# A change to a kernel

A Trainium2 kernel in raw Bass. Each change is traced through the code before it is run; then its result is given, and at the end why.

## The inputs

From the reference program:

~~~python
D_MODEL = 2048
BATCH = 1
SEQ = 256
DEPTH = 1
DEC_BATCH = 8
DEC_SEQ = 8
PAST_LEN = 256
PAGE_SIZE = 128
HEAD_DIM = 128
NSA_HEADS = 8
NSA_KV_HEADS = 2
NSA_GROUP = NSA_HEADS // NSA_KV_HEADS
CMP_LEN = 32
CMP_STRIDE = 16
SEL_BLOCK = 64
SEL_TOP_N = 16
WINDOW = 512
FORCE_BONUS = 1.0e4
MOBA_HEADS = 4
MOBA_BLOCK = 256
MOBA_TOP_K = 3
MEM_HEADS = 4
N_MEM = 256
NSA_Q_BLOCK = 64
MOBA_Q_BLOCK = 32
NSA_WIDTH = NSA_HEADS * HEAD_DIM
NSA_KV_WIDTH = NSA_KV_HEADS * HEAD_DIM
MOBA_WIDTH = MOBA_HEADS * HEAD_DIM
MEM_WIDTH = MEM_HEADS * HEAD_DIM
N_BRANCH = 3
IN_SPLITS = (NSA_WIDTH, 2 * NSA_KV_WIDTH, 2 * NSA_KV_WIDTH, 2 * NSA_KV_WIDTH, 3 * NSA_HEADS, NSA_WIDTH,
             MOBA_WIDTH, 2 * MOBA_WIDTH, MOBA_WIDTH, MEM_WIDTH, MEM_WIDTH, N_BRANCH * D_MODEL)
IN_WIDTH = sum(IN_SPLITS)
RMS_EPS = 1e-6
NEG_INF = -1e30
kernel_name = 'hybrid_nsa_moba_memory_step'
_drawn_inputs = setup_inputs
def setup_inputs(seed: int = 0) -> dict:
    key = jax.random.key(seed)
    ks = jax.random.split(key, 24)
    f32 = jnp.float32
    n_pages = PAST_LEN // PAGE_SIZE
    n_pool = (5 * DEC_BATCH * n_pages + 3) // 4
    win_rows = min(WINDOW, PAST_LEN)
    def nrm(k, shape, scale):
        return jax.random.normal(k, shape, f32) * scale
    page_table = jax.random.permutation(ks[0], n_pool)[:DEC_BATCH * n_pages].reshape(DEC_BATCH, n_pages).astype(jnp.int32)
    return {
        'x_prompt': nrm(ks[1], (BATCH, SEQ, D_MODEL), 1.0),
        'x_sample': nrm(ks[2], (DEC_BATCH, DEC_SEQ, D_MODEL), 1.0),
        'cache_cmp_kv': nrm(ks[3], (DEPTH, n_pool, PAGE_SIZE, 2, NSA_KV_HEADS, HEAD_DIM), 1.0),
        'cache_sel_kv': nrm(ks[4], (DEPTH, n_pool, PAGE_SIZE, 2, NSA_KV_HEADS, HEAD_DIM), 1.0),
        'cache_moba_kv': nrm(ks[5], (DEPTH, n_pool, PAGE_SIZE, 2, MOBA_HEADS, HEAD_DIM), 1.0),
        'cache_win_kv': nrm(ks[6], (DEPTH, DEC_BATCH, win_rows, 2, NSA_KV_HEADS, HEAD_DIM), 1.0),
        'cache_mem_kv': nrm(ks[7], (DEPTH, DEC_BATCH, N_MEM, 2, MEM_HEADS, HEAD_DIM), 1.0),
        'page_table': page_table,
        'mem_prompt': nrm(ks[8], (BATCH, N_MEM, D_MODEL), 1.0),
        'norm_g': 1.0 + nrm(ks[9], (DEPTH, D_MODEL), 0.1),
        'w_in': nrm(ks[10], (DEPTH, D_MODEL, IN_WIDTH), D_MODEL ** -0.5),
        'phi_pos': nrm(ks[11], (DEPTH, 2, CMP_LEN, HEAD_DIM), 0.1),
        'phi_w1': nrm(ks[12], (DEPTH, 2, CMP_LEN, HEAD_DIM, HEAD_DIM), (CMP_LEN * HEAD_DIM) ** -0.5),
        'phi_w2': nrm(ks[13], (DEPTH, 2, HEAD_DIM, HEAD_DIM), HEAD_DIM ** -0.5),
        'mem_norm_g': 1.0 + nrm(ks[14], (DEPTH, D_MODEL), 0.1),
        'w_mem_kv': nrm(ks[15], (DEPTH, D_MODEL, 2 * MEM_WIDTH), D_MODEL ** -0.5),
        'w_br_nsa': nrm(ks[16], (DEPTH, NSA_WIDTH, D_MODEL), NSA_WIDTH ** -0.5),
        'w_br_moba': nrm(ks[17], (DEPTH, MOBA_WIDTH, D_MODEL), MOBA_WIDTH ** -0.5),
        'w_br_mem': nrm(ks[18], (DEPTH, MEM_WIDTH, D_MODEL), MEM_WIDTH ** -0.5),
        'w_out': nrm(ks[19], (DEPTH, D_MODEL, D_MODEL), D_MODEL ** -0.5),
        'final_norm_g': 1.0 + nrm(ks[20], (D_MODEL,), 0.1),
    }
def setup_inputs(seed=0):
    import zlib
    import numpy as np
    out = dict(_drawn_inputs(seed))
    spreads = {}
    factors = {'phi_pos': 5.805}
    for name, (base, spread) in spreads.items():
        noise = np.random.default_rng([zlib.crc32(name.encode()), seed]).standard_normal(out[name].shape)
        drawn = base * np.exp(spread * noise) if base else spread * noise
        out[name] = jnp.asarray(drawn.astype(out[name].dtype))
    for name, factor in factors.items():
        out[name] = (out[name] * factor).astype(out[name].dtype)
    return out
~~~

## The kernel

This version passes the check below. Parts that the changes do not touch are left out, as marked.

~~~python
import numpy as np
import concourse.bass as bass
from concourse import mybir
from contextlib import ExitStack
P = 128
D_MODEL, SEQ, DEC_BATCH, DEC_SEQ, PAST, PAGE = 2048, 256, 8, 8, 256, 128
HD, NSA_H, GROUPS, MOBA_H, MEM_H, N_MEM = 128, 8, 2, 4, 4, 256
REP = NSA_H // GROUPS
CMP_LEN, CMP_STRIDE = 32, 16
N_CMP = SEQ // CMP_STRIDE - 1
EPS = 1e-6
NEG = -1e30
KB = D_MODEL // P
N_SMP = DEC_BATCH * DEC_SEQ
TOK = SEQ + N_SMP
HEADS = NSA_H + MOBA_H + MEM_H
PAGES = PAST // PAGE
KEYS_S = PAST + DEC_SEQ
SEQS = DEC_BATCH + 1
SCALE = HD ** -0.5
W_CMP, W_SEL, W_WIN, W_GN = 1024, 1536, 2048, 2560
W_ZN, W_QB, W_KB, W_ZB, W_QM, W_ZM, W_GM = 2584, 3608, 4120, 5144, 5656, 6168, 6680
# ... lines 23 to 28 stand in the diff
ALU = mybir.AluOpType
ACT = mybir.ActivationFunctionType
AX = mybir.AxisListType.X
class Chain:
    def __init__(self, eng, sem):
        self.eng, self.sem, self.n, self.reg, self.per, self.at = eng, sem, 0, None, 0, 0
    def loop(self, reg, per):
        self.reg, self.per, self.at = reg, per, 0
# ... lines 37 to 39 left out
        self.reg, self.at = None, 0
    def add(self, ins):
        self.at += 1
        ins.then_inc(self.sem, 1)
        return self.n + self.at if self.reg is None else self.reg * self.per + (self.n + self.at)
    def wait(self, mark):
        self.eng.wait_ge(self.sem, mark)
    def link(self, ins):
        self.wait(self.add(ins))
    def settle(self):
        self.n, self.at = self.n + self.at, 0
def build(nc, A):
    ctx = ExitStack()
    with ctx:
        def sem(name):
            return ctx.enter_context(nc.semaphore(name))
        BASE = 16512
        LIMIT = 229344
        ctx.enter_context(nc.sbuf_tensor("arena", [P, (LIMIT - BASE) // 4 - 64], f32))
        top = [BASE]
        def at(name, shape, dt, offset):
            size = 4 * int(np.prod(shape[1:]))
            assert offset % 32 == 0 and offset + size <= LIMIT - 64, (name, offset, size)
            return nc.alloc_sbuf_tensor_at(name, shape, dt, offset=offset)
        def fixed(name, shape, dt=f32):
            t = at(name, shape, dt, top[0])
            top[0] += -(-4 * int(np.prod(shape[1:])) // 32) * 32
            return t
        raw = fixed("raw", [P, 2, KB, P])
        w_hi = fixed("w_hi", [P, 2, KB, P], f32r)
        w_lo = fixed("w_lo", [P, 2, KB, P], f32r)
        h_hi = fixed("h_hi", [P, KB, TOK], f32r)
        h_lo = fixed("h_lo", [P, KB, TOK], f32r)
        ident = fixed("ident", [P, P])
        ones = fixed("ones", [P, P])
        gains = fixed("gains", [P, 3, KB])
# ... lines 76 to 85 left out
        st = fixed("st", [P, 16])
# ... lines 87 to 94 left out
        F = top[0]
        Z_, O_, Q_, K_, V_, G_ = F, F + 20480, F + 40960, F + 61440, F + 81920, F + 94208
        x_t = at("x_t", [P, KB, TOK], f32, Z_)
# ... lines 98 to 111 left out
        inv_m = at("inv_m", [P, N_MEM], f32, G_ + 7168)
        w_gn = at("w_gn", [P, KB, NGP], f32, G_ + 8192)
        fold = at("fold", [P, NGP], f32, G_ + 10240)
        hx = at("hx", [P, 2, 288], f32, G_ + 7168)
        he = at("he", [P, 2, 288], f32, G_ + 9472)
        z_t = at("z_t", [P, HEADS, TOK], f32, Z_)
        o_t = at("o_t", [P, HEADS, TOK], f32, O_)
# ... lines 119 to 126 stand in the diff
        p_x = fixed("p_x", [P, 2, SEQ])
        assert top[0] <= K_ + 4 * 4 * TOK
        top[0] = G_ + 4608
        pt_ab = fixed("pt_ab", [P, 2, 512])
        pt_x = fixed("pt_x", [P, 2, SEQ])
        vc_g = fixed("vc_g", [P, P])
        z_tmp = fixed("z_tmp", [P, TOK])
        p_c = at("p_c", [P, 2, P], f32, Z_ + 15 * 4 * TOK)
        top[0] = K_
# ... lines 136 to 143 left out
        top[0] = V_
# ... lines 145 to 149 left out
        top[0] = G_
# ... lines 151 to 156 left out
        top[0] = G_ + 4608
        vs_new = fixed("vs_new", [P, 8 * P])
        ptb = [fixed(f"ptb{n}", [P, 3, P]) for n in range(2)]
        top[0] = used_up
        oz = fixed("oz", [P, 2, TOK])
        g12 = fixed("g12", [P, 2, 2, TOK])
        assert top[0] <= F
# ... lines 164 to 175 stand in the diff
        vnew_dram = nc.dram_tensor("vnew_scratch", [N_SMP, 8 * P], f32, kind="Internal").ap()
        def two(name):
            return [sem(f"{name}{u}") for u in range(2)]
        raw_ready, hi_ready, lo_ready, mm_done, w_free = [two(n) for n in ("raw_ready", "hi_ready", "lo_ready", "mm_done", "w_free")]
        v_out, g12_rdy = two("v_out"), two("g12_rdy")
        m_in, x_in, raw0_in, raw1_in = [[sem(f"{name}{n}") for n in range(4)] for name in ("m_in", "x_in", "raw0_in", "raw1_in")]
        v_raw_in = [sem(f"v_raw_in{n}") for n in range(4)]
        v_hi_rdy, v_lo_rdy = sem("v_hi_rdy"), sem("v_lo_rdy")
        (gains_in, ones_rdy, wg0_rdy, hi1_rdy, lo1_rdy, x_squared, m_squared, x_summed, m_summed, ss_done, rms_v, rms_r, hi_x, lo_x, hi_m, lo_m, gn_in, gn_rdy, gn_done, gn_copied,
         consts_in, g_turned, g_tanh, g_rows, pages_in, cmp_in, pos_in, own_cmp, hid_x, hid_e, hid_rdy, kc_done,
         kc_rdy, v_turned, v_rows_rdy, kv_out, gate_wr, gate_rd, vnew_wr, win_wr) = [sem(n) for n in (
             "gains_in ones_rdy wg0_rdy hi1_rdy lo1_rdy x_squared m_squared x_summed m_summed ss_done rms_v rms_r hi_x lo_x hi_m lo_m gn_in gn_rdy gn_done gn_copied "
             "consts_in g_turned g_tanh g_rows pages_in cmp_in pos_in own_cmp hid_x hid_e hid_rdy kc_done "
             "kc_rdy v_turned v_rows_rdy kv_out gate_wr gate_rd vnew_wr win_wr").split()]
        (s_ready, vc_rdy, max_rdy, exp_done, p_ready, pt_ready, pt_copied, o_ready, o_copied, z_rdy, z_tanh, z_done, g0_rdy,
         smp_saved, pt_win_copied) = [sem(n) for n in ("s_ready vc_rdy max_rdy exp_done p_ready pt_ready pt_copied o_ready "
                                        "o_copied z_rdy z_tanh z_done g0_rdy smp_saved pt_win_copied").split()]
        (b_staged, kt_in, vs_in, bs_ready, bvc_rdy, bmax_rdy, bexp_done, bp_ready, bpt_ready, bpt_copied, brow_ready,
# ... lines 194 to 205 stand in the diff
            flat = p_x[:].rearrange("p q n -> p (q n)")
            if i >= MOBA_H:
                return p_x[:, q, :]
            return flat[:, P:3 * P] if q else flat[:, 0:P]
        @block.sync
        def _(sp):
            def weight_tile(u, j):
                sp.wait_ge(lo_ready[u], j + 1)
# ... lines 214 to 220 left out
            def memory_rows(n):
                sp.dma_start(m_t[:, 4 * n:4 * n + 4, :], A["m_t"][:, 4 * n:4 * n + 4, :]).then_inc(m_in[n], 16)
            def page_of(b, n):
                return sp.value_load(pages[0:1, b * PAGES + n:b * PAGES + n + 1], min_val=0, max_val=A["n_pool"] - 1)
            def compression_page(b, n):
                page = page_of(b, n)
                for c in range(2):
                    sp.dma_start(cmp_t[:, c, 2 * b:2 * b + 2, n * PAGE:(n + 1) * PAGE],
                                 A["cmp_pages"][bass.ds(page, 1), c, :, :, :].rearrange("a p g r -> p (a g) r")).then_inc(cmp_in, 16)
            for u in range(2):
                sp.sem_inc(raw_ready[u], 16)
            sp.dma_start(gains[:], A["gains"]).then_inc(gains_in, 16)
            for n in range(4):
                sp.dma_start(raw[:, 0, 4 * n:4 * n + 4, :].rearrange("p k c -> p (k c)"),
                             A["stream"][0, :, 4 * n * P:(4 * n + 4) * P]).then_inc(raw0_in[n], 16)
# ... lines 236 to 268 left out
            def load_values(b):
                for n in range(PAGES):
                    page = page_of(b, n)
                    sp.dma_start(vs_sel[:, n, :], A["sel_v"][bass.ds(page, 1)].rearrange("a p c -> p (a c)")).then_inc(vs_in, 16)
                    sp.dma_start(vs_moba[:, n, :], A["moba_v"][bass.ds(page, 1)].rearrange("a p c -> p (a c)")).then_inc(vs_in, 16)
                sp.dma_start(vs_win[:], A["win_v"][b].rearrange("n p c -> p n c")).then_inc(vs_in, 16)
                sp.dma_start(vs_mem[:], A["mem_v"][b].rearrange("n p c -> p n c")).then_inc(vs_in, 16)
                sp.dma_start(vs_new[0:DEC_SEQ, :], vnew_dram[b * DEC_SEQ:(b + 1) * DEC_SEQ, :]).then_inc(vs_in, 16)
            for i in range(NSA_H):
                weight_tile(1, J_Z + i + 1)
                if i == NSA_H - 1:
                    sp.wait_ge(o_ready, NSA_H)
                    sp.wait_ge(vnew_wr, 16)
                    sp.wait_ge(new_zero, 1)
                    load_values(0)
                weight_tile(0, J_Z + i + 2)
                if i == NSA_H - 2:
                    sp.wait_ge(s_ready, 3 * NSA_H)
                    sp.wait_ge(kv_out, 32)
                    sp.wait_ge(smp_saved, 2)
                    load_keys(0)
                if i == NSA_H - 1:
                    sp.wait_ge(bs_ready, 3)
                    load_keys(1)
            for b in range(DEC_BATCH):
                weight_tile(1, J_G0 + b + 1)
                if b + 1 < DEC_BATCH:
                    sp.wait_ge(brow_ready, b + 1)
                    load_values(b + 1)
                weight_tile(0, J_G0 + b + 2)
                if b + 2 < DEC_BATCH:
                    sp.wait_ge(bs_ready, 3 * (b + 2))
# ... lines 301 to 311 stand in the diff
                pool.sem_inc(v_out[u], 16)
            pool.dma_start(w_gn[:], A["w_gn"]).then_inc(gn_in, 16)
            pool.dma_start(fold[:], A["fold"]).then_inc(gn_in, 16)
            pool.wait_ge(mm_done[1], 4)
            pool.dma_start(pages[:], A["page_table"]).then_inc(pages_in, 16)
            for dst, name in ((w_phi2, "phi_w2"), (dist, "dist"), (mask_cmp, "mask_cmp"),
                              (vis_cmp, "vis_cmp"), (slopes, "slopes"), (ident, "ident")):
                pool.dma_start(dst[:], A[name]).then_inc(consts_in, 16)
# ... lines 320 to 332 left out
            for u in range(2):
                pool.wait_ge(mm_done[u], J_MEM + 5)
            pool.dma_start(cmp_t[:, :, 2 * SEQS, :], A["phi_pos"]).then_inc(pos_in, 16)
            for u in range(2):
                pool.wait_ge(w_free[u], J_CMP + 2 + 1)
            pool.dma_start(A["mem_out"][0:4].rearrange("t p c -> p t c"), kv_t[:, 12:16, 0:N_MEM]).then_inc(kv_out, 16)
            pool.dma_start(A["kv_out"][0:12].rearrange("t p c -> p t c"), kv_t[:, 0:12, :]).then_inc(kv_out, 16)
            for u in range(2):
                pool.wait_ge(w_free[u], J_V + 1)
            nc.gpsimd.tensor_copy(q_smp[:].rearrange("p b h t -> p h b t"), q_t[:, :, SEQ:TOK].rearrange("p h (b t) -> p h b t", t=DEC_SEQ)).then_inc(smp_saved, 1)
            nc.gpsimd.tensor_copy(k_smp[:], kv_t[:, 4:12, SEQ:TOK]).then_inc(smp_saved, 1)
# ... lines 344 to 346 left out
            for dst, name in ((bias_nsa, "bias_nsa"), (bias_moba, "bias_moba")):
                pool.dma_start(dst[:], A[name]).then_inc(bias_in, 16)
# ... lines 349 to 351 left out
            for b in range(DEC_BATCH):
# ... lines 353 to 355 left out
                nc.gpsimd.tensor_copy(kt_nsa[:, :, PAST:KEYS_S], k_smp[:, 0:4, cols]).then_inc(b_staged, 1)
                nc.gpsimd.tensor_copy(kt_moba[:, :, PAST:KEYS_S], k_smp[:, 4:8, cols]).then_inc(b_staged, 1)
                nc.gpsimd.tensor_copy(qb_pad[:, :, 0:DEC_SEQ], q_smp[:, b, NSA_H:HEADS, :]).then_inc(b_staged, 1)
                if b == 0:
                    pool.wait_ge(o_ready, NSA_H)
                    nc.gpsimd.memset(vs_new[:], 0.0).then_inc(new_zero, 1)
            for n in range(DEC_BATCH):
                pool.wait_ge(mm_done[1], J_MRG + 2 * n + 2)
# ... lines 364 to 382 stand in the diff
                pool.wait_ge(v_out[u], 16 * 7)
        @block.scalar
        def _(act):
            def split_hi(u, j):
                act.wait_ge(raw_ready[u], j * 16 + 16)
                act.wait_ge(mm_done[u], j + 1)
                nc.scalar.activation(w_hi[:, u], raw[:, u], ACT.Copy).then_inc(hi_ready[u], 1)
            act.sem_inc(v_rows_rdy, 2)
            for n in range(4):
                act.dma_start(x_t[:, 4 * n:4 * n + 2, :], A["x_t"][:, 4 * n:4 * n + 2, :]).then_inc(x_in[n], 16)
            for n in range(4):
                act.dma_start(raw[:, 1, 4 * n:4 * n + 4, :].rearrange("p k c -> p (k c)"),
                              A["stream"][1, :, 4 * n * P:(4 * n + 4) * P]).then_inc(raw1_in[n], 16)
            def high_part(hi, x, gain, n, done):
                for kb in range(4 * n, 4 * n + 4):
                    nc.scalar.activation(hi[:, kb, :], x[:, kb, :], ACT.Identity, scale=gains[:, gain, kb:kb + 1]).then_inc(done, 1)
            def square(sq, x, n, done):
                nc.scalar.activation(sq[:, 4 * n:4 * n + 4], x[:, 4 * n:4 * n + 4], ACT.Square).then_inc(done, 1)
# ... lines 401 to 406 left out
            for n in range(4):
                act.wait_ge(raw1_in[n], 16)
                nc.scalar.activation(w_hi[:, 1, 4 * n:4 * n + 4], raw[:, 1, 4 * n:4 * n + 4], ACT.Copy).then_inc(hi1_rdy, 1)
# ... lines 410 to 496 left out
            def sample_exps(b):
                act.wait_ge(bmax_rdy, b * 3 + 1)
                nc.scalar.activation(pb_nsa[:, 0:KEYS_S], pb_nsa[:, 0:KEYS_S], ACT.Exp, bias=nmx[:, 0:1], accum_out=sums[:, 0:1]).then_inc(bexp_done, 1)
                nc.scalar.activation(pb_nsa[0:64, 288:288 + N_CMP], S0[0:64, 272:272 + N_CMP], ACT.Exp, bias=nmx[0:64, 1:2],
                                     accum_out=sums[0:64, 1:2]).then_inc(bexp_done, 1)
# ... lines 502 to 527 left out
            def gate0_tile(u, b):
                split_hi(u, b + (J_G0 + 1))
                act.wait_ge(w_free[u], b + (J_G0 + 2))
                nc.scalar.activation(g0_t[:, b * 2 + u, :], g0_t[:, b * 2 + u, :], ACT.Tanh, scale=0.5).then_inc(g0_rdy, 1)
            for b in range(DEC_BATCH):
# ... lines 533 to 536 left out
                nc.scalar.activation(o_win[:], OB[:, 64:P], ACT.Copy).then_inc(bo_copied, 1)
                nc.scalar.activation(o_t[:, NSA_H:HEADS, SEQ + b * DEC_SEQ:SEQ + (b + 1) * DEC_SEQ],
                                     OB[:, P:3 * P].rearrange("p (h t) -> p h t", t=32)[:, :, 0:DEC_SEQ], ACT.Copy).then_inc(bo_copied, 1)
                gate0_tile(1, b)
            def oz_high(h0, h1):
                for h in range(h0, h1):
                    act.wait_ge(oz_rdy, h + 1)
                    nc.scalar.activation(oz_hi[:, h, :], oz[:, h % 2, :], ACT.Copy).then_inc(oz_hi_rdy, 1)
            oz_high(0, 4)
            for k in range(KB // 2):
                for br in range(2):
                    for u in range(2):
                        split_hi(u, k * 3 + (J_MRG + br + 1))
                        act.wait_ge(w_free[u], k * 3 + (J_MRG + br + 2))
                        nc.scalar.activation(g12[:, u, br, :], g12[:, u, br, :], ACT.Tanh, scale=0.5).then_inc(g12_rdy[u], 1)
                        if k == 0 and br * 2 + u < 3:
                            oz_high(4 + 4 * (br * 2 + u), 8 + 4 * (br * 2 + u))
                for u in range(2):
# ... lines 555 to 565 stand in the diff
            def split_lo(u, j):
                dve.wait_ge(hi_ready[u], j + 1)
                nc.vector.tensor_tensor(w_lo[:, u], raw[:, u], w_hi[:, u].bitcast(f32), ALU.subtract).then_inc(lo_ready[u], 1)
            for u in range(2):
                dve.sem_inc(lo_ready[u], 1)
                dve.sem_inc(w_free[u], 1)
            dve.sem_inc(hi_ready[0], 1)
            dve.sem_inc(lo_ready[0], 1)
            dve.sem_inc(mrg_lo_rdy, 1)
            nc.vector.memset(ones[:], 1.0).then_inc(ones_rdy, 1)
            def root_input(n, total, v_sem):
                nc.vector.tensor_scalar(rt[:, 0, 0:n], total, 1.0 / D_MODEL, EPS, ALU.mult, ALU.add).then_inc(v_sem, 1)
            def inverse_root(n, out, r_sem, count):
                v, t, y = rt[:, 0, 0:n], rt[:, 1, 0:n], out[:, 0:n]
                dve.wait_ge(r_sem, count)
# ... lines 581 to 585 left out
            def low_part(lo, x, hi, gain, n, ready, done):
                for kb in range(4 * n, 4 * n + 4):
                    dve.wait_ge(ready, kb + 1)
                    nc.vector.scalar_tensor_tensor(lo[:, kb, :], x[:, kb, :], gains[:, gain, kb:kb + 1], hi[:, kb, :].bitcast(f32),
                                                   ALU.mult, ALU.subtract).then_inc(done, 1)
            def key_tile(n, bk, j):
                dve.wait_ge(mm_done[n % 2], j + 2)
                nc.vector.tensor_tensor(kv_t[:, 4 + n, :], bk[:, 0:TOK], inv[:], ALU.mult).then_inc(w_free[n % 2], 1)
# ... lines 594 to 677 left out
            for k in range(2):
                for u in range(2):
# ... lines 680 to 682 left out
                    rows = kv_t[:, 2 * k + u, 0:SEQ].rearrange("p (g n s) -> p g s n", g=PAGES, s=CMP_STRIDE)
# ... lines 684 to 697 left out
            def hidden_in(c):
                bk = (S0, S1)[c]
# ... lines 700 to 817 left out
            def z_gated(u, i):
                slot = z_t[:, i * 2 + u, :]
# ... lines 820 to 864 left out
            def oz_split(h0, h1):
                for h in range(h0, h1, 2):
                    for u in range(2):
                        if h:
                            dve.wait_ge(oz_lo_rdy, h + u - 1)
                        nc.vector.scalar_tensor_tensor(oz[:, u, :], o_t[:, h + u, :], 0.5, z_t[:, h + u, :], ALU.mult,
                                                       ALU.mult).then_inc(oz_rdy, 1)
                    for u in range(2):
                        dve.wait_ge(oz_hi_rdy, h + u + 1)
                        nc.vector.tensor_tensor(oz_lo[:, h + u, :], oz[:, u, :], oz_hi[:, h + u, :].bitcast(f32),
                                                ALU.subtract).then_inc(oz_lo_rdy, 1)
            dve.wait_ge(o_copied, NSA_H)
            dve.wait_ge(bo_copied, 3 * DEC_BATCH)
            oz_split(0, 4)
            for k in range(KB // 2):
                for br in range(2):
                    for u in range(2):
                        dve.wait_ge(mm_done[u], k * 3 + (J_MRG + br + 2))
                        nc.vector.tensor_tensor(g12[:, u, br, :], W[u][:, 0:TOK], inv[:], ALU.mult).then_inc(w_free[u], 1)
# ... lines 884 to 886 left out
                for u in range(2):
                    banks = ((S0, S1, S2), (P0, P1, OB))[u]
                    dve.wait_ge(mm_done[u], k * 3 + (J_MRG + 4))
                    dve.wait_ge(g0_rdy, KB)
                    dve.wait_ge(g12_rdy[u], k * 2 + 2)
                    dve.wait_ge(mrg_lo_rdy, k * 2 + (u + 1))
                    nc.vector.scalar_tensor_tensor(bt[:, 0, :], g0_t[:, k * 2 + u, :], 1.0, banks[0][:, 0:TOK], ALU.add, ALU.mult)
                    ch.link(nc.vector.scalar_tensor_tensor(bt[:, 1, :], g12[:, u, 0, :], 1.0, banks[1][:, 0:TOK], ALU.add, ALU.mult))
                    nc.vector.scalar_tensor_tensor(bt[:, 2, :], g12[:, u, 1, :], 1.0, banks[2][:, 0:TOK], ALU.add,
                                                   ALU.mult).then_inc(w_free[u], 1)
                    ch.link(nc.vector.tensor_tensor(bt[:, 0, :], bt[:, 0, :], bt[:, 1, :], ALU.add))
                    dve.wait_ge(w_free[u], k * 3 + (J_MRG + 4))
# ... lines 899 to 939 stand in the diff
                pe.sem_inc(mm_done[u], 1)
            def part(u, j, hi, lo, n, kbs, out=None, first=0, last=KB - 1, spare=False):
                if kbs[0] == 0:
                    pe.wait_ge(lo_ready[u], j + 2)
                    if not spare:
                        pe.wait_ge(w_free[u], j + 1)
                out = W[u] if out is None else out
                for kb in kbs:
                    nc.tensor.matmul(out[:, 0:n], w_hi[:, u, kb, :], hi[:, kb, :], start=(kb == first), stop=False)
                    nc.tensor.matmul(out[:, 0:n], w_hi[:, u, kb, :], lo[:, kb, :], start=False, stop=False)
                    mm = nc.tensor.matmul(out[:, 0:n], w_lo[:, u, kb, :], hi[:, kb, :], start=False, stop=(kb == last))
                if kbs[-1] == KB - 1:
                    mm.then_inc(mm_done[u], 1)
            ALL, PART_A, PART_B, PART_C = range(KB), range(0, 5), range(5, 10), range(10, KB)
# ... lines 954 to 961 left out
            for kb in range(KB):
                if kb % 4 == 0:
                    pe.wait_ge(x_in[kb // 4], 32)
                    pe.wait_ge(wg0_rdy, kb // 4 + 1)
                mm = nc.tensor.matmul(W[0][:, 0:TOK], raw[:, 0, kb, :], x_t[:, kb, :], start=(kb == 0), stop=(kb == KB - 1))
            mm.then_inc(mm_done[0], 1)
# ... lines 968 to 1053 left out
            def prompt_scores(i):
# ... lines 1055 to 1057 left out
                c0 = N_CMP + P
# ... lines 1059 to 1067 left out
                c1 = P if i < MOBA_H else SEQ
# ... lines 1069 to 1073 left out
            def prompt_turn(i):
# ... lines 1075 to 1087 left out
                else:
                    for kb in range(2):
                        for q in range(2):
                            c0 = P * (kb ^ (1 - q))
# ... lines 1092 to 1115 left out
            def sample_scores(b):
# ... lines 1117 to 1129 left out
                for g in range(GROUPS):
                    h0 = (b * 2 + g) * N_CMP
# ... lines 1132 to 1206 left out
            for k in range(KB // 2):
# ... lines 1208 to 1210 left out
                for u in range(2):
                    banks = ((S0, S1, S2), (P0, P1, OB))[u]
                    j = k * 3 + (J_MRG + 2)
                    for bk, h0, h1 in ((banks[0], 0, 8), (banks[1], 8, 12), (banks[2], 12, 16)):
                        if k == 0 and u == 0:
                            for h in range(h0, h1, 2):
                                pe.wait_ge(oz_lo_rdy, h + 2)
# ... lines 1218 to 1243 stand in the diff
    a = {k: np.asarray(v) for k, v in inputs.items()}
    n_pool = a["cache_sel_kv"].shape[1]
    def tiles(m, c0, n):
        return m[:, c0:c0 + n * P].reshape(KB, P, n, P).transpose(2, 1, 0, 3).reshape(n, P, KB * P)
    w_in = a["w_in"][0]
    w_br = np.concatenate([a["w_br_nsa"][0], a["w_br_moba"][0], a["w_br_mem"][0]], 0)
    sel, win, mob = tiles(w_in, W_SEL, 4), tiles(w_in, W_WIN, 4), tiles(w_in, W_KB, 8)
    g = tiles(w_in, W_GM, 48)
    br = tiles(w_br, 0, KB)
    merge = [x for k in range(KB // 2) for x in (g[16 + 2 * k:18 + 2 * k], g[32 + 2 * k:34 + 2 * k], br[2 * k:2 * k + 2])]
    w_q = np.concatenate([tiles(w_in, 0, 8), tiles(w_in, W_QB, 4), tiles(w_in, W_QM, 4)], 0)
    phi = a["phi_w1"][0].reshape(2, 2, CMP_STRIDE, HD, HD).transpose(0, 1, 3, 2, 4).reshape(4, P, KB * P)
# ... lines 1256 to 1262 stand in the diff
    def keys_t(x):
        return x.transpose(0, 3, 2, 1)
    q, s = np.arange(SEQ)[:, None], np.arange(SEQ)[None, :]
    dist = np.where(s <= q, s - q, NEG).astype(np.float32)
    dist = np.concatenate([dist[:P, P:], dist[:P, :P], dist[P:]], 1)
    ends = np.arange(N_CMP) * CMP_STRIDE + CMP_LEN - 1
    seen = ends[None, :] <= np.arange(SEQ)[:, None]
# ... lines 1270 to 1283 left out
    w_gn = np.zeros((P, KB, NGP), np.float32)
    w_gn[:, :, :NG] = w_in[:, W_GN:W_GN + NG].reshape(KB, P, NG).transpose(1, 0, 2)
    pos = np.zeros((P, 2, PAST), np.float32)
    pos[:, :, :CMP_LEN] = a["phi_pos"][0].transpose(2, 0, 1)
    host = {
        "w_gn": w_gn, "fold": np.tile(np.eye(NGP, dtype=np.float32), (P // NGP, 1)),
        "stream": stream,
# ... lines 1291 to 1296 stand in the diff
        "cmp_pages": cmp_c.transpose(0, 2, 4, 3, 1).reshape(n_pool, 2, HD, GROUPS, PAGE // CMP_STRIDE, CMP_STRIDE
                                                            ).swapaxes(4, 5).reshape(n_pool, 2, HD, GROUPS, PAGE),
        "sel_k": keys_t(sel_c[:, :, 0]), "sel_v": sel_c[:, :, 1].reshape(n_pool, PAGE, -1),
        "moba_k": keys_t(moba_c[:, :, 0]), "moba_v": moba_c[:, :, 1].reshape(n_pool, PAGE, -1),
        "win_k": keys_t(win_c[:, :, 0]), "win_v": win_c[:, :, 1].reshape(DEC_BATCH, 2, P, -1),
        "mem_k": keys_t(mem_c[:, :, 0]), "mem_v": mem_c[:, :, 1].reshape(DEC_BATCH, 2, P, -1),
        "cache_win": win_c.reshape(DEC_BATCH, PAST, -1),
# ... lines 1304 to 1310 stand in the diff
        arrays["in_" + name] = np.ascontiguousarray(v)
        A[name] = nc.dram_tensor("in_" + name, v.shape, mybir.dt.from_np(v.dtype), kind="ExternalInput").ap()
    for name, shape in out_shapes.items():
# ... lines 1314 to 1320 stand in the diff
        both = np.stack([kv[:, ks], kv[:, vs]], 1)
        return both[:SEQ][None, None], both[SEQ:].reshape(1, DEC_BATCH, DEC_SEQ, 2, -1, HD)
    cmp_p, cmp_s = pick([0, 1], [2, 3])
    sel_p, sel_s = pick([4, 5], [12, 13])
    win_p, win_s = pick([6, 7], [14, 15])
    mob_p, mob_s = pick([8, 9, 10, 11], [16, 17, 18, 19])
    win_all = np.concatenate([res["out_win_old"].reshape(1, DEC_BATCH, PAST, 2, GROUPS, HD), win_s], 2)
# ... lines 1328 to 1330 left out
    return tuple(np.ascontiguousarray(v) for v in out)
~~~

## The check

Each version is built for the chip and then run in the instruction-level simulator with its race detector on. The run must end, and the outputs must be finite and agree with the reference within bounds. A version can fail by a data race, a semaphore race, a deadlock, NaN or inf, wrong values, a read of memory that it has not written, or a refusal by the build. The simulator fills memory that was never written with NaN and refuses most reads of bytes that still belong to an earlier tile.

## Change 1, to the kernel above

~~~diff
--- before.py
+++ after.py
@@ -23,6 +23,7 @@
 NG = 3 * NSA_H
 J_K, J_MEM, J_CMP, J_Q, J_PHI, J_V, J_Z, J_G0, J_MRG, J_OUT, J_END = 0, 4, 8, 10, 16, 20, 24, 32, 40, 64, 72
 NGP = 32
+OC = 512
 f32 = mybir.dt.float32
 f32r = mybir.dt.float32r
 i32 = mybir.dt.int32
@@ -119,8 +120,8 @@
         g0_t = at("g0_t", [P, KB, TOK], f32, Q_)
         oz_hi = at("oz_hi", [P, HEADS, TOK], f32r, Z_)
         oz_lo = at("oz_lo", [P, HEADS, TOK], f32r, O_)
-        mrg_hi = at("mrg_hi", [P, KB, TOK], f32r, K_)
-        mrg_lo = at("mrg_lo", [P, KB, TOK], f32r, K_ + 20480)
+        mrg = at("mrg", [P, KB, 2 * TOK], f32r, K_)
+        mrg_hi = mrg[:, :, 0:TOK]
         top[0] = K_
         p_sel = fixed("p_sel", [P, 384])
         p_win = fixed("p_win", [P, 384])
@@ -164,12 +165,13 @@
         top[0] = K_ + 40960
         bt = fixed("bt", [P, 3, TOK])
         top[0] = Z_
-        y_t = fixed("y_t", [P, KB, TOK])
-        y_out = fixed("y_out", [P, KB, TOK])
-        y_sq = fixed("y_sq", [P, 2, TOK])
-        y_ss = fixed("y_ss", [P, TOK])
-        y_last = fixed("y_last", [P, TOK])
-        y_diag = fixed("y_diag", [P, 3, P])
+        y_t = fixed("y_t", [P, 3, D_MODEL])
+        y_out = fixed("y_out", [P, 3, D_MODEL])
+        y_gain = fixed("y_gain", [P, D_MODEL])
+        y_sq = fixed("y_sq", [P, OC])
+        y_ss = fixed("y_ss", [P, 4, 3])
+        y_v3, y_m, y_f, y_tmp = [fixed(name, [P, 3]) for name in ("y_v3", "y_m", "y_f", "y_tmp")]
+        assert top[0] <= K_
         bank = [ctx.enter_context(nc.psum_tensor(f"bank{n}", [P, 512], f32)) for n in range(8)]
         W, (S0, S1, S2, P0, P1, OB) = bank[:2], bank[2:]
         gate_dram = nc.dram_tensor("gate_scratch", [N_SMP, NG], f32, kind="Internal").ap()
@@ -194,12 +196,15 @@
          brow_copied, bo_ready, bo_copied, pad_zero, new_zero, pc_zero, pb_zero, bias_in) = [
             sem(n) for n in ("b_staged kt_in vs_in bs_ready bvc_rdy bmax_rdy bexp_done bp_ready bpt_ready bpt_copied "
                              "brow_ready brow_copied bo_ready bo_copied pad_zero new_zero pc_zero pb_zero bias_in").split()]
-        (oz_rdy, oz_hi_rdy, oz_lo_rdy, mrg_rdy, mrg_hi_rdy, mrg_lo_rdy, y_in, y_sums, y_squared, y_ssd, y_v, y_r, y_turned, y_inv, y_rdy, y_wr) = [
-            sem(n) for n in ("oz_rdy oz_hi_rdy oz_lo_rdy mrg_rdy mrg_hi_rdy mrg_lo_rdy y_in y_sums y_squared y_ssd y_v y_r "
-                             "y_turned y_inv y_rdy y_wr").split()]
+        (oz_rdy, oz_hi_rdy, oz_lo_rdy, mrg_rdy, mrg_hi_rdy, mrg_lo_rdy, y_in, y_done, y_put, y_zero, y_squared, y_v, y_r, y_fac, y_gained, y_rdy, y_rdy_act, y_wr) = [
+            sem(n) for n in ("oz_rdy oz_hi_rdy oz_lo_rdy mrg_rdy mrg_hi_rdy mrg_lo_rdy y_in y_done y_put y_zero y_squared y_v y_r "
+                             "y_fac y_gained y_rdy y_rdy_act y_wr").split()]
         dve_chain = sem("dve_chain")
         carrier = sem("carrier")
         block = ctx.enter_context(nc.Block())
+        out_sets = ((W[0], W[1], S0), (S2, P0, P1))
+        rows_of = (N_SMP, P, P)
+        halves = (slice(0, N_SMP), slice(N_SMP, P))
         def one(t, idx, n=TOK, first=0):
             return t[:, bass.ds(idx, 1), first:first + n].rearrange("p a c -> p (a c)")
         def cross_rows(i, q):
@@ -301,11 +306,20 @@
                     load_keys(b + 2)
             weight_tile(1, J_MRG + 1)
             weight_tiles(J_MRG + 2, J_END)
-            for n in range(8):
-                sp.wait_ge(y_rdy, 2 * (n + 1))
-                sp.dma_start(A["y_out"][2 * n:2 * n + 2].rearrange("t p c -> p t c"),
-                             y_out[:, 2 * n:2 * n + 2, :]).then_inc(y_wr, 16)
-            sp.wait_ge(y_wr, 128)
+            half = D_MODEL // 2
+            sp.wait_ge(y_rdy, 1)
+            sp.dma_start(A["y_out"][0:P, 0:half], y_out[:, 1, 0:half]).then_inc(y_wr, 16)
+            sp.wait_ge(y_rdy_act, 1)
+            sp.dma_start(A["y_out"][SEQ:TOK], y_out[0:N_SMP, 0, :]).then_inc(y_wr, 16)
+            sp.wait_ge(y_rdy, 2)
+            sp.dma_start(A["y_out"][0:P, half:], y_out[:, 1, half:]).then_inc(y_wr, 16)
+            sp.wait_ge(y_rdy_act, 2)
+            sp.dma_start(A["y_out"][P:SEQ, 0:half], y_out[:, 2, 0:half]).then_inc(y_wr, 16)
+            for n in range(2):
+                sp.wait_ge(y_rdy, 3 + n)
+                sp.dma_start(A["y_out"][P:SEQ, half + n * OC:half + (n + 1) * OC],
+                             y_out[:, 2, half + n * OC:half + (n + 1) * OC]).then_inc(y_wr, 16)
+            sp.wait_ge(y_wr, 6 * 16)
         @block.gpsimd
         def _(pool):
             for u in range(2):
@@ -364,19 +378,11 @@
                 pool.dma_start(A["win_old"][n], A["cache_win"][n]).then_inc(win_wr, 16)
             for u in range(2):
                 pool.wait_ge(mm_done[u], J_OUT + 1)
-            pool.dma_start(y_t[:], A["x_t"]).then_inc(y_in, 16)
+            pool.dma_start(y_t[:, 1:3, :], A["x_rows"][0:SEQ].rearrange("(n p) c -> p n c", p=P)).then_inc(y_in, 16)
+            pool.dma_start(y_t[0:N_SMP, 0, :], A["x_rows"][SEQ:TOK]).then_inc(y_in, 16)
             pool.wait_ge(mrg_rdy, KB)
-            nc.gpsimd.memset(y_ss[:], 0.0).then_inc(y_sums, 1)
-            with pool.Fori(0, KB // 2 - 1) as k:
-                for u in range(2):
-                    pool.wait_ge(w_free[u], k + (J_OUT + 2))
-                    nc.gpsimd.tensor_tensor(y_sq[:, u, :], one(y_t, k * 2 + u), one(y_t, k * 2 + u), ALU.mult).then_inc(y_sums, 1)
-                    pool.wait_ge(y_sums, k * 4 + (2 * u + 2))
-                    nc.gpsimd.tensor_tensor(y_ss[:], y_ss[:], y_sq[:, u, :], ALU.add).then_inc(y_sums, 1)
-            pool.wait_ge(w_free[0], J_END + 1)
-            nc.gpsimd.tensor_tensor(y_sq[:, 0, :], y_t[:, KB - 2, :], y_t[:, KB - 2, :], ALU.mult).then_inc(y_sums, 1)
-            pool.wait_ge(y_sums, 2 * KB - 2)
-            nc.gpsimd.tensor_tensor(y_ss[:], y_ss[:], y_sq[:, 0, :], ALU.add).then_inc(y_sums, 1)
+            pool.dma_start(y_gain[:], A["gain_rows"]).then_inc(y_in, 16)
+            nc.gpsimd.memset(y_ss[:], 0.0).then_inc(y_zero, 1)
             pool.wait_ge(win_wr, 16 * DEC_BATCH)
             pool.wait_ge(kv_out, 32)
             for u in range(2):
@@ -555,11 +561,30 @@
                     split_hi(u, k * 3 + (J_MRG + 3))
                     act.wait_ge(mrg_rdy, k * 2 + u + 1)
                     nc.scalar.activation(mrg_hi[:, k * 2 + u, :], bt[:, 0, :], ACT.Copy).then_inc(mrg_hi_rdy, 1)
-            with act.Fori(0, KB // 2 - 1) as k:
-                for u in range(2):
-                    split_hi(u, k + (J_OUT + 1))
-            act.wait_ge(y_v, 1)
-            nc.scalar.activation(st[:, 3:6], st[:, 0:3], ACT.Sqrt).then_inc(y_r, 1)
+            def squared(g, n):
+                r = slice(0, rows_of[n])
+                act.wait_ge(y_put, 3 * g + n + 1)
+                nc.scalar.activation(y_sq[r, :], y_t[r, n, g * OC:(g + 1) * OC], ACT.Square,
+                                     accum_out=y_ss[r, g, n:n + 1]).then_inc(y_squared, 1)
+            def root(n0, n1, count):
+                act.wait_ge(y_v, count)
+                nc.scalar.activation(y_f[:, n0:n1], y_m[:, n0:n1], ACT.Sqrt).then_inc(y_r, 1)
+            def scaled(n, rows, c0, c1, count):
+                act.wait_ge(y_fac, count)
+                nc.scalar.activation(y_out[0:rows, n, c0:c1], y_out[0:rows, n, c0:c1], ACT.Copy, scale=y_f[0:rows, n:n + 1]).then_inc(y_rdy_act, 1)
+            act.wait_ge(y_zero, 1)
+            for t in range(2, KB):
+                split_hi(t % 2, J_OUT + t // 2)
+                if t >= 5 and t % 4 == 1:
+                    for n in range(3):
+                        squared(t // 4 - 1, n)
+            squared(3, 0)
+            squared(3, 1)
+            root(0, 2, 1)
+            act.wait_ge(y_gained, 11)
+            scaled(0, N_SMP, 0, D_MODEL, 1)
+            root(2, 3, 2)
+            scaled(2, P, 0, D_MODEL // 2, 2)
         @block.vector
         def _(dve):
             ch = Chain(dve, dve_chain)
@@ -899,41 +924,76 @@
                     nc.vector.tensor_tensor(bt[:, 0, :], bt[:, 0, :], bt[:, 2, :], ALU.add).then_inc(mrg_rdy, 1)
                     split_lo(u, k * 3 + (J_MRG + 3))
                     dve.wait_ge(mrg_hi_rdy, k * 2 + (u + 1))
-                    nc.vector.tensor_tensor(mrg_lo[:, k * 2 + u, :], bt[:, 0, :], mrg_hi[:, k * 2 + u, :].bitcast(f32),
+                    nc.vector.tensor_tensor(mrg[:, k * 2 + u, TOK:TOK + N_SMP], bt[:, 0, SEQ:TOK],
+                                            mrg[:, k * 2 + u, SEQ:TOK].bitcast(f32), ALU.subtract)
+                    nc.vector.tensor_tensor(mrg[:, k * 2 + u, TOK + N_SMP:], bt[:, 0, 0:SEQ], mrg[:, k * 2 + u, 0:SEQ].bitcast(f32),
                                             ALU.subtract).then_inc(mrg_lo_rdy, 1)
-            def out_block(u, k):
-                dve.wait_ge(mm_done[u], k + (J_OUT + 2))
-                nc.vector.scalar_tensor_tensor(one(y_t, k * 2 + u), W[u][:, 0:TOK], 0.5, one(y_t, k * 2 + u), ALU.mult,
-                                               ALU.add).then_inc(w_free[u], 1)
-            split_lo(0, J_OUT + 1)
-            dve.wait_ge(y_in, 16)
-            out_block(0, 0)
-            out_block(1, 0)
-            split_lo(1, J_OUT + 1)
-            with dve.Fori(1, KB // 2 - 1) as k:
-                for u in range(2):
-                    out_block(u, k)
-                    split_lo(u, k + (J_OUT + 1))
-            for u in range(2):
-                dve.wait_ge(mm_done[u], J_END + 1)
-                nc.vector.scalar_tensor_tensor(y_t[:, KB - 2 + u, :], W[u][:, 0:TOK], 0.5, y_t[:, KB - 2 + u, :], ALU.mult,
-                                               ALU.add).then_inc(w_free[u], 1)
-            dve.wait_ge(w_free[1], J_END + 1)
-            nc.vector.tensor_tensor(y_last[:], y_t[:, KB - 1, :], y_t[:, KB - 1, :], ALU.mult).then_inc(y_squared, 1)
-            v, y, t = st[:, 0:3], st[:, 3:6], st[:, 6:9]
-            dve.wait_ge(y_ssd, 1)
-            nc.vector.tensor_scalar(v, S0[:, 0:3], 1.0 / D_MODEL, EPS, ALU.mult, ALU.add).then_inc(y_v, 1)
+            def out_sample(g):
+                bk = out_sets[g % 2][0]
+                slot = y_t[0:N_SMP, 0, g * OC:(g + 1) * OC]
+                dve.wait_ge(y_done, 2 * g + 1)
+                ch.link(nc.vector.scalar_tensor_tensor(slot, bk[halves[0], :], 0.5, slot, ALU.mult, ALU.add))
+                nc.vector.scalar_tensor_tensor(slot, bk[halves[1], :], 0.5, slot, ALU.mult, ALU.add).then_inc(y_put, 1)
+            def out_prompt(g, n):
+                slot = y_t[:, n, g * OC:(g + 1) * OC]
+                if n == 1:
+                    dve.wait_ge(y_done, 2 * g + 2)
+                else:
+                    dve.wait_ge(mm_done[1], J_OUT + 2 * g + 3)
+                nc.vector.scalar_tensor_tensor(slot, out_sets[g % 2][n][:], 0.5, slot, ALU.mult, ALU.add).then_inc(y_put, 1)
+            def gained_rows(g, n):
+                r, c = slice(0, rows_of[n]), slice(g * OC, (g + 1) * OC)
+                dve.wait_ge(y_put, 3 * g + n + 1)
+                nc.vector.tensor_tensor(y_out[r, n, c], y_t[r, n, c], y_gain[r, c], ALU.mult).then_inc(y_gained, 1)
+            def mean(n0, n1):
+                nc.vector.scalar_tensor_tensor(y_m[:, n0:n1], y_ss[:, 3, n0:n1], 1.0 / D_MODEL, y_v3[:, n0:n1], ALU.mult, ALU.add).then_inc(y_v, 1)
+            def newton(n0, n1):
+                v, y, t = y_m[:, n0:n1], y_f[:, n0:n1], y_tmp[:, n0:n1]
+                ch.link(nc.vector.reciprocal(y, y))
+                ch.link(nc.vector.scalar_tensor_tensor(t, y, -0.5, y, ALU.mult, ALU.mult))
+                ch.link(nc.vector.tensor_tensor(t, t, v, ALU.mult))
+                nc.vector.scalar_tensor_tensor(y, t, 1.5, y, ALU.add, ALU.mult).then_inc(y_fac, 1)
+            def scaled(n, c0, c1):
+                nc.vector.tensor_scalar_mul(y_out[:, n, c0:c1], y_out[:, n, c0:c1], y_f[:, n:n + 1]).then_inc(y_rdy, 1)
+            for t in range(2, KB):
+                if t >= 5 and t % 4 == 1:
+                    g = t // 4 - 1
+                    if g == 0:
+                        dve.wait_ge(y_in, 48)
+                    out_sample(g)
+                    out_prompt(g, 1)
+                    out_prompt(g, 2)
+                split_lo(t % 2, J_OUT + t // 2)
+                if t >= 5 and t % 4 == 1:
+                    for n in range(3):
+                        gained_rows(g, n)
+            dve.wait_ge(y_squared, 9)
+            ch.link(nc.vector.tensor_tensor(y_v3[:], y_ss[:, 0, :], y_ss[:, 1, :], ALU.add))
+            ch.link(nc.vector.tensor_tensor(y_v3[:], y_v3[:], y_ss[:, 2, :], ALU.add))
+            ch.link(nc.vector.tensor_scalar(y_v3[:], y_v3[:], 1.0 / D_MODEL, EPS, ALU.mult, ALU.add))
+            out_sample(3)
+            gained_rows(3, 0)
+            out_prompt(3, 1)
+            gained_rows(3, 1)
+            dve.wait_ge(y_squared, 11)
+            mean(0, 2)
             dve.wait_ge(y_r, 1)
-            ch.link(nc.vector.reciprocal(y, y))
-            ch.link(nc.vector.scalar_tensor_tensor(t, y, -0.5, y, ALU.mult, ALU.mult))
-            ch.link(nc.vector.tensor_tensor(t, t, v, ALU.mult))
-            ch.link(nc.vector.scalar_tensor_tensor(y, t, 1.5, y, ALU.add, ALU.mult))
-            for n in range(3):
-                nc.vector.tensor_scalar_mul(y_diag[:, n, :], ident[:], st[:, 3 + n:4 + n]).then_inc(y_turned, 1)
-            dve.wait_ge(y_inv, 1)
-            for kb in range(KB):
-                nc.vector.scalar_tensor_tensor(y_out[:, kb, :], y_t[:, kb, :], gains[:, 2, kb:kb + 1], S1[:, 0:TOK],
-                                               ALU.mult, ALU.mult).then_inc(y_rdy, 1)
+            newton(0, 2)
+            dve.wait_ge(y_fac, 1)
+            dve.wait_ge(y_gained, 11)
+            scaled(1, 0, D_MODEL // 2)
+            out_prompt(3, 2)
+            last = slice(3 * OC, D_MODEL)
+            dve.wait_ge(y_put, 12)
+            ch.link(nc.vector.tensor_tensor_reduce(out=y_out[:, 2, last], in0=y_t[:, 2, last], in1=y_t[:, 2, last], scale=1.0, scalar=0.0,
+                                                   op0=ALU.mult, op1=ALU.add, accum_out=y_ss[:, 3, 2:3]))
+            mean(2, 3)
+            scaled(1, D_MODEL // 2, D_MODEL)
+            dve.wait_ge(y_r, 2)
+            newton(2, 3)
+            dve.wait_ge(y_fac, 2)
+            scaled(2, D_MODEL // 2, 3 * OC)
+            nc.vector.scalar_tensor_tensor(y_out[:, 2, last], y_t[:, 2, last], y_f[:, 2:3], y_gain[:, last], ALU.mult, ALU.mult).then_inc(y_rdy, 1)
         @block.tensor
         def _(pe):
             for u in range(2):
@@ -1218,26 +1278,38 @@
                                 part(u, j, oz_hi, oz_lo, TOK, range(h, h + 2), bk, h0, h1 - 1)
                         else:
                             part(u, j, oz_hi, oz_lo, TOK, range(h0, h1), bk, h0, h1 - 1)
-            pe.wait_ge(mrg_lo_rdy, KB)
-            part(0, J_OUT, mrg_hi, mrg_lo, TOK, range(0, KB - 1))
-            pe.wait_ge(mrg_lo_rdy, KB + 1)
-            part(0, J_OUT, mrg_hi, mrg_lo, TOK, range(KB - 1, KB))
-            part(1, J_OUT, mrg_hi, mrg_lo, TOK, ALL)
-            with pe.Fori(1, KB // 2) as k:
-                for u in range(2):
-                    part(u, k + J_OUT, mrg_hi, mrg_lo, TOK, ALL)
-            firsts = (0, P, TOK - P)
-            pe.wait_ge(y_sums, 2 * KB - 1)
-            for n, first in enumerate(firsts):
-                nc.tensor.matmul(S0[:, n:n + 1], y_ss[:, first:first + P], ones[:, 0:1], start=(n == 0), stop=False, skip_group_check=True)
-            pe.wait_ge(y_squared, 1)
-            for n, first in enumerate(firsts):
-                mm = nc.tensor.matmul(S0[:, n:n + 1], y_last[:, first:first + P], ones[:, 0:1], start=False, stop=True, skip_group_check=True)
-            mm.then_inc(y_ssd, 1)
-            for n, (c0, c1) in enumerate(((0, P), (P, SEQ), (SEQ, TOK))):
-                pe.wait_ge(y_turned, n + 1)
-                mm = nc.tensor.matmul(S1[:, c0:c1], ones[:], y_diag[:, n, P - (c1 - c0):P], start=True, stop=True)
-            mm.then_inc(y_inv, 1)
+            def out_tile(t):
+                u, g, q = t % 2, t // 4, t % 4
+                sample, *prompt = out_sets[g % 2]
+                pe.wait_ge(lo_ready[u], J_OUT + t // 2 + 2)
+                if t == 0:
+                    pe.wait_ge(w_free[0], J_OUT + 1)
+                    pe.wait_ge(w_free[1], J_OUT)
+                if t == 4:
+                    pe.wait_ge(w_free[1], J_OUT + 1)
+                if g >= 2 and q == 0:
+                    pe.wait_ge(y_put, 3 * (g - 1))
+                if g == 0:
+                    pe.wait_ge(mrg_lo_rdy, 4 * q + 5)
+                high, low = [[w[:, u, 4 * i:4 * i + 4, :].rearrange("p k c -> p (k c)") for i in range(4)] for w in (w_hi, w_lo)]
+                for i in range(4):
+                    kb = 4 * q + i
+                    both = mrg[:, kb, SEQ:TOK + N_SMP]
+                    nc.tensor.matmul(sample[:], both, high[i], start=(kb == 0), stop=False)
+                    mm = nc.tensor.matmul(sample[:], both, low[i], start=False, stop=(kb == KB - 1))
+                if q == 3:
+                    mm.then_inc(y_done, 1)
+                for n in range(2):
+                    for i in range(4):
+                        kb, h0, l0 = 4 * q + i, n * P, TOK + N_SMP + n * P
+                        nc.tensor.matmul(prompt[n][:], mrg[:, kb, h0:h0 + P], high[i], start=(kb == 0), stop=False)
+                        nc.tensor.matmul(prompt[n][:], mrg[:, kb, l0:l0 + P], high[i], start=False, stop=False)
+                        mm = nc.tensor.matmul(prompt[n][:], mrg[:, kb, h0:h0 + P], low[i], start=False, stop=(kb == KB - 1))
+                    if n == 0 and q == 3:
+                        mm.then_inc(y_done, 1)
+                mm.then_inc(mm_done[u], 1)
+            for t in range(KB):
+                out_tile(t)
 def kernel(**inputs):
     import concourse.bacc as bacc
     from concourse.bass_utils import run_bass_kernel_spmd
@@ -1256,7 +1328,8 @@
     stream = np.concatenate([
         sel[:2], win[:2], mob[:4], tiles(a["w_mem_kv"][0], 0, 8), tiles(w_in, W_CMP, 4), w_q[:12],
         np.stack([w_q[12:], phi], 1).reshape(8, P, KB * P), sel[2:], win[2:], mob[4:],
-        tiles(w_in, W_ZN, 8), tiles(w_in, W_ZB, 4), tiles(w_in, W_ZM, 4), g[:16], *merge, tiles(a["w_out"][0], 0, KB)], 0)
+        tiles(w_in, W_ZN, 8), tiles(w_in, W_ZB, 4), tiles(w_in, W_ZM, 4), g[:16], *merge,
+        a["w_out"][0].reshape(4, 4, P, 4, OC).transpose(3, 0, 2, 1, 4).reshape(KB, P, KB * P)], 0)
     assert stream.shape[0] == 2 * J_END
     def blocks_t(x):
         return x.reshape(-1, KB, P).transpose(2, 1, 0)
@@ -1291,6 +1364,7 @@
         "x_t": blocks_t(x),
         "m_t": blocks_t(a["mem_prompt"].reshape(N_MEM, D_MODEL)),
         "gains": np.stack([a["norm_g"][0], a["mem_norm_g"][0], a["final_norm_g"]]).reshape(3, KB, P).transpose(2, 0, 1),
+        "x_rows": x, "gain_rows": np.tile(a["final_norm_g"][None, :], (P, 1)),
         "page_table": a["page_table"].reshape(1, -1),
         "phi_w2": a["phi_w2"][0].transpose(1, 0, 2),
         "phi_pos": pos.reshape(P, 2, PAGES, PAGE // CMP_STRIDE, CMP_STRIDE).swapaxes(3, 4).reshape(P, 2, PAST),
@@ -1304,7 +1378,7 @@
         "dist": dist, "mask_cmp": mask_cmp, "vis_cmp": vis, "slopes": slopes,
         "bias_nsa": bias_nsa, "bias_moba": bias_moba.reshape(P, KEYS_S), "ident": np.eye(P, dtype=np.float32),
     }
-    out_shapes = {"y_out": (KB, P, TOK), "kv_out": (20, P, TOK), "mem_out": (8, P, N_MEM), "win_old": (DEC_BATCH, PAST, 4 * HD)}
+    out_shapes = {"y_out": (TOK, D_MODEL), "kv_out": (20, P, TOK), "mem_out": (8, P, N_MEM), "win_old": (DEC_BATCH, PAST, 4 * HD)}
     nc = bacc.Bacc("TRN2", target_bir_lowering=False, num_devices=1)
     A, arrays = {"n_pool": n_pool}, {}
     for name, v in host.items():
@@ -1314,7 +1388,7 @@
         A[name] = nc.dram_tensor("out_" + name, shape, f32, kind="ExternalOutput").ap()
     build(nc, A)
     res = run_bass_kernel_spmd(nc, [arrays], core_ids=[0]).results[0]
-    y = res["out_y_out"].reshape(D_MODEL, TOK).T
+    y = res["out_y_out"]
     kv = res["out_kv_out"].transpose(2, 0, 1)
     mem = res["out_mem_out"].transpose(2, 0, 1)
     def pick(ks, vs):
~~~

### Trace

1. Inventory by hunk.
- `OC = 512`.
- `mrg` [P,16,640] f32r at K_ replaces two tensors; `mrg_hi` becomes a view.
- The tail buffers at Z_ take row layout: `y_t`, `y_out`, `y_gain`, `y_sq`, `y_ss`, small ones.
- Semaphores: `y_done y_put y_zero y_fac y_gained y_rdy_act` appear; `y_sums y_ssd y_turned y_inv` go. `out_sets` names six banks.
- sync: six output DMAs. gpsimd: three input DMAs and a memset. scalar: splits, squares, roots, scalings.
- vector: two low-part writes into `mrg`, PSUM evacuation, gain, Newton step. tensor: `out_tile(0..15)`.
- Host: reordered `w_out`, `x_rows`, `gain_rows`, new `y_out` shape.

2. Space. `y_t` and `y_out` take 24576 bytes each, `y_gain` 8192, `y_sq` 2048, `y_ss` 48 padded to 64, four small tensors 32 each. The sum is 59584, against K_ - Z_ = 61440, so the assert holds. `mrg` takes 16*640*4 = 40960, ending where `bt` begins.

3. Do new `mrg` slots hit live sample buffers? Slot kb lies at K_ + 2560*kb. The first write follows `dve.wait_ge(bo_copied, 3 * DEC_BATCH)` and the merge matmuls, so sample outputs have been copied. The buffer declarations are partly left out, but the old pair covered the same 40960 bytes in the same phase.

4. Weight order. `reshape(4,4,P,4,OC).transpose(3,0,2,1,4)` gives (g,q,p,i,c). Stream tile 4g+q holds, for each i, 512 columns of row block 4q+i. In `w_hi` that is blocks 4i to 4i+3, just what `high[i]` flattens. Shapes are lhsT [128,128], moving [128,512], output one bank.

5. Split counts. `mm_done` and `w_free` begin at 1, so tile j leaves j+2. `lo_ready` for tile j is j+2. The merge loop at k=7 splits j = 40+21+3 = 64 = J_OUT for both u. The new loop starts at t=2, `split_hi(0, 65)`; t=9 gives (1,68), t=15 gives (1,71). PE waits `J_OUT + t // 2 + 2`: 66 at t=0, 73 at t=15. These agree.

6. Are PSUM banks free? At t=0, set 0 is W[0], W[1], S0. `w_free[0]` at 65 follows the k=7 read whose banks include S0. `w_free[1]` at 64 follows tile 62, the last reader of W[1]. At t=4, S2 is covered by the former and P0/P1 by `pe.wait_ge(w_free[1], J_OUT + 1)`. Set 0 is reused at t=8 after `y_put` 3, set 1 at t=12 after `y_put` 6. Each group adds exactly three puts, so reuse follows all reads.

7. Is `mrg` ready? `mrg_lo_rdy` starts at 1; after kb it is kb+2. q=0 needs kb 3, value 5; q=3 needs kb 15, value 17. The wait `4 * q + 5` gives both. The sample low write carries no increment, but the next in-order Vector instruction does; the Trainium skill's VectorE page says the next operation starts once the pipeline empties, unless unheld. Coverage by the later increment is also how the first `bt` write is treated.

8. Arithmetic. `mrg[:, kb, 256:384]` holds 64 high sample columns, then 64 low. PSUM rows 0-63 gain high times both weights and rows 64-127 low times both. `out_sample` adds both halves times 0.5. Its second operation reads PSUM from partition 64 and SBUF from 0: only one SBUF input, so the two-SBUF-input quadrant hazard does not arise. `ch.link` orders the in-place read. Prompt banks receive high-high, low-high and high-low.

9. Evacuation waits. Tile 4g+3 adds `y_done` after the sample and after prompt 0, giving 2g+1 and 2g+2. Prompt 1 waits `mm_done[1]` at 64+2g+3; tile 3 leaves 64+1+2 = 67. At g=3, 73 is tile 15's value. While Vector reads one bank, PE writes another of the set or the other set.

10. Can the engines block each other? At t=5 Vector needs tile 3, whose splits precede. It reaches `y_put` 3, then `split_lo(1, 66)` needs Scalar's `split_hi(1, 66)`, which Scalar issues before its squares; that needs tile 3 only. t=9 and t=13 repeat this. PE at t=8 needs `y_put` 3, made before Vector's t=5 split. No cycle forms.

11. Tail overlays. Gpsimd loads `y_t` after both `mm_done` reach 65, so PE has finished with `oz_hi` and `oz_lo`. `y_gain` and `y_ss` overlay `g0_t`; `mrg_rdy` 16 follows its last read. Scalar writes `y_sq` only after `y_zero`. Vector waits `y_in` 48, the total of all three DMAs. Rows 64-127 of `y_t[:,0]` are unwritten, but `rows_of[0]` is 64. The same rows of `y_ss[:, :, 0]` were zeroed before `mean` reads them.

12. `y_sq` is written by consecutive Scalar squares with no `y_squared` wait between. Is this an unordered write pair? ScalarE's queue is strict FIFO, and nobody reads `y_sq`. Yet the passing Vector code guards a same-engine overwrite of `oz` with `oz_lo_rdy`, which hints at a strict detector. The Trainium skill does not say that two same-engine writes need a semaphore. This stays a modest doubt.

13. Normalisation. `y_squared` is 9 after three groups, then 10 and 11. `y_v3` operations are linked. `mean(0,2)` raises `y_v` to 1, root raises `y_r` to 1, Newton `y_fac` to 1. For column 2, the linked reduction writes `y_ss[:,3,2:3]`, then `y_v`, `y_r` and `y_fac` reach 2. Gained rows count 9, 10, 11; both scaling engines wait for 11. The last 512 columns of row block 2 are made directly after the linked scratch use.

14. Output. Vector produces `y_rdy` 1 to 4, Scalar `y_rdy_act` 1 and 2. Each DMA's slice matches its count; six DMAs give 96. Rows 0-127, 128-255 and 256-319 are all covered. The definition of `x` is left out; `x_rows` needs it as [320,2048].

15. Operands. `ACT.Copy` with a per-partition scale and `tensor_tensor_reduce` with `ALU.mult` and `ALU.add` are new forms. ScalarE takes a scale pointer and no bias is given; the signature of the reduction cannot be checked from the printed lines.

16. Weighing. No count disagrees and no stale read was found. The riskiest new access is reuse of set 0 at t=8, closed by `pe.wait_ge(y_put, 3 * (g - 1))`. What remains is `y_sq` overwriting, possibly a data race, and then a builder refusal. The forecast is a pass.

Verdict before the run: it passes the check (chance of passing: 73 in 100).

### Result

The version failed with a data race.

~~~text
RaceCondition: Single-core race (core 0)
WRITE(y_sq_134) without proper synchronization with prior op WRITE(y_sq_134) which is Activation instruction #454, but this WRITE is only synchronized with Activation instructions through #452.
Prior Instruction I-2493 : ACT Activation wait:S[y_put]>=1 out=[dt.float32@y_sq_134_set:[[512, 64], [1, 512]], dt.float32@y_ss_135_set:[[12, 64], [1, 1]]] in=[dt.float32@y_t_131_set:[[6144, 64], [1, 512]], 0, 1, 0] func=ActivationFunctionType.Square  update:S[y_squared]++1
Current Instruction I-2495 : ACT Activation wait:S[y_put]>=2 out=[dt.float32@y_sq_134_set:[[512, 128], [1, 512]], dt.float32@y_ss_135_set+1:[[12, 128], [1, 1]]] in=[dt.float32@y_t_131_set+2048:[[6144, 128], [1, 512]], 0, 1, 0] func=ActivationFunctionType.Square  update:S[y_squared]++1
~~~

## Trying a fix

Step 12 names this pair. Prior I-2493, #454, waits `y_put` 1 and is `squared(0, 0)`; current I-2495 waits `y_put` 2 and is `squared(0, 1)`. Both write `y_sq`, with cover only through #452. Each overwrite needs a wait on its predecessor's `y_squared` count.

~~~diff
--- before.py
+++ after.py
@@ -565,4 +565,6 @@
                 r = slice(0, rows_of[n])
                 act.wait_ge(y_put, 3 * g + n + 1)
+                if g or n:
+                    act.wait_ge(y_squared, 3 * g + n)
                 nc.scalar.activation(y_sq[r, :], y_t[r, n, g * OC:(g + 1) * OC], ACT.Square,
                                      accum_out=y_ss[r, g, n:n + 1]).then_inc(y_squared, 1)
~~~

Calls run in the order (0, 0) to (2, 2), then (3, 0) and (3, 1), so `3 * g + n` is exactly the number of earlier squares, 1 to 10. Every rewrite of `y_sq` then follows its predecessor. Scalar waits only on its own earlier increments, so no cycle arises and no space changes. The remaining risk is a later fault hidden by the stop at the second square, above all in the tail's reduction and scaling. Chance of passing: 85 in 100.

The patched version passed the check.

The pass confirms that the missing wait was the fault and that no second one lay behind it for this check; the patched version was not run on a chip. It cures the fault. The skipped first call has the count 0. Each square now starts only after the one before it has completed. "Each overwrite needs a wait" is too wide: before `squared(3, 0)` Vector has already waited for `y_squared` 9 when it makes the tenth `y_put`, so the added wait is redundant there. "Scalar waits only on its own earlier increments" holds for the added wait alone: `squared` still waits for Vector's `y_put` too.

## Why change 1 failed

The rule behind the message: two overlapping writes on ScalarE need a semaphore path from the first one's completion to the second, or an explicit drain between them. The second put of group 0 is no such path, because Vector waits for no square before it. Before the change, Pool wrote the squares, into two slots of `y_sq`, with waits on its own `y_sums` between them.

A chip would very likely be unharmed (not run). No printed line reads `y_sq`, and the sums go to separate columns of `y_ss`. The Trainium skill's PSUM page calls ScalarE's queue strict FIFO, yet its ScalarE page says that back-to-back ACTIVATEs overlap by about 93 ns, so queue order does not replace the checker's rule.

The trace in hindsight. Step 12 found the place and then let it go: "This stays a modest doubt". It relied on strict FIFO and on nobody reading `y_sq`. The first is issue order, and the second bears on harm, not on whether two writes are ordered. The deciding evidence was printed. The passing Vector code waits on its own count, `dve.wait_ge(oz_lo_rdy, h + u - 1)`, before it reuses `oz`, and the Pool code that the change removed waited on its own count as well. Listing the waits between the first square and the second leaves only `y_put` at 2, a count that no square feeds. Step 16 then ranked this below a pass although nothing had closed it.

Step 7 also leaned on the VectorE pipeline flush to cover the sample low write that has no increment. The skill's VectorE page says that the flush is not a data-visibility fence. The patched version keeps that pair of writes and the check accepts it, but the reason given was not sound.

To carry over. When a change makes consecutive ScalarE instructions write one scratch buffer, even one that is never read, look for a wait that can pass only after the earlier write has completed, on its own count or on a count that in turn waited for it; a wait on another engine's counter that does not depend on that write does not order the pair for the checker.
